# A change to a kernel

A Trainium2 kernel in raw Bass. Each change is traced through the code before it is run; then its result is given, and at the end why.

## The inputs

From the reference program:

~~~python
D_MODEL = 1024
BATCH = 1
SEQ = 512
DEPTH = 2
DEC_BATCH = 8
DEC_SEQ = 8
PAST_LEN = 1024
PAGE_SIZE = 128
HEAD_DIM = 64
POOL_WINDOWS = (2, 4, 8, 16)
POOL_GROUP = D_MODEL // 16
POOL_WIDTH = POOL_GROUP * len(POOL_WINDOWS)
POOL_BUF = max(POOL_WINDOWS) - 1
ATT_WIDTH = 3 * D_MODEL // 8
ATT_HEADS = ATT_WIDTH // HEAD_DIM
DILATED_GROUPS = ((128, 1), (512, 4), (2048, 16))
ATT_BUF = max(w for w, _ in DILATED_GROUPS)
ROPE_DIM = HEAD_DIM // 4
ROPE_THETA = 500000.0
NEG_INF = -1e30
RWKV_WIDTH = 3 * D_MODEL // 8
RWKV_HEADS = RWKV_WIDTH // HEAD_DIM
DECAY_LORA = 64
ICLR_LORA = 64
GATE_LORA = 128
RWKV_PROJ = 3 * RWKV_WIDTH + DECAY_LORA + ICLR_LORA + GATE_LORA
GN_EPS = HEAD_DIM * 1e-5
MIX_WIDTH = POOL_WIDTH + ATT_WIDTH + RWKV_WIDTH
IN_WIDTH = POOL_WIDTH + 3 * ATT_WIDTH + RWKV_PROJ
N_KEYS = 128
N_EXPERTS = N_KEYS * N_KEYS
PEER_HEADS = 8
PEER_TOPK = 16
PEER_QDIM = 256
PEER_BLOCK = 128
RMS_EPS = 1e-6
~~~

The reference program's inputs, by name, type and shape:

~~~text
x_prompt: float32 [1, 512, 1024]
x_sample: float32 [8, 8, 1024]
state_pool: float32 [2, 8, 15, 256]
cache_k: float32 [2, 8, 1024, 6, 64]
cache_v: float32 [2, 8, 1024, 6, 64]
state_shift: float32 [2, 8, 1408]
state_wkv: float32 [2, 8, 6, 64, 64]
norm1_g: float32 [2, 1024]
norm2_g: float32 [2, 1024]
final_g: float32 [1024]
w_in: float32 [2, 1024, 2816]
w_out: float32 [2, 1024, 1024]
pool_w: float32 [2, 4, 64, 64]
pool_scale: float32 [2, 256]
rwkv_mu: float32 [2, 1408]
rwkv_w0: float32 [2, 384]
rwkv_w_up: float32 [2, 64, 384]
rwkv_a0: float32 [2, 384]
rwkv_a_up: float32 [2, 64, 384]
rwkv_g_up: float32 [2, 128, 384]
rwkv_k_k: float32 [2, 384]
rwkv_k_a: float32 [2, 384]
rwkv_r_k: float32 [2, 6, 64]
rwkv_ln_w: float32 [2, 384]
rwkv_ln_b: float32 [2, 384]
peer_wq: float32 [2, 1024, 2048]
peer_subkeys: float32 [2, 8, 2, 128, 128]
peer_u: float32 [2, 16384, 1024]
peer_v: float32 [2, 16384, 1024]
~~~

## The kernel

This version passes the check below. Parts that the changes do not touch are left out, as marked.

~~~python
from contextlib import ExitStack, contextmanager
from collections import namedtuple
import numpy as np
import concourse.bass as bass
from concourse import mybir
F32 = mybir.dt.float32
F32R = mybir.dt.float32r
U32 = mybir.dt.uint32
BF16 = mybir.dt.bfloat16
ALU = mybir.AluOpType
ACT = mybir.ActivationFunctionType
X = mybir.AxisListType.X
# ... lines 13 to 15 left out
KD = D // P
# ... lines 17 to 20 left out
ROWS = [P, P, P, P, TS_]
# ... lines 22 to 24 left out
HEADS = 6
PAIRS = HEADS // 2
# ... lines 27 to 34 left out
CH = 64
NCH = TP_ // CH
# ... lines 37 to 94 left out
        ps = ctx.enter_context(psum(nc, "norm_ps", [P, 4, 4, P], F32))
# ... lines 96 to 174 left out
def project(nc, m, w, blocks, out):
    odd = blocks % 2
    with ExitStack() as ctx:
# ... lines 178 to 180 left out
        ps = ctx.enter_context(psum(nc, "proj_ps", [P, 4, 512], F32))
        with stage(nc, "even_in", "odd_in", "hi", "lo", "made", "copied_lo", "copied_hi") as (block, s):
            landed = (s.even_in, s.odd_in)
            @block.sync
            def _(sp):
# ... lines 186 to 190 left out
                with sp.Fori(0, blocks // 2 - 1) as i:
                    for j in range(2):
                        refill(i, j)
                if odd:
                    refill(blocks // 2 - 1, 0)
            @block.tensor
            def _(pe):
                def body(i, first, js=(0, 1)):
                    for j in js:
                        pe.wait_ge(s.lo, i * 2 + (j + 1))
                        for half in range(2):
                            t = slice(half * HALF, (half + 1) * HALF)
# ... lines 203 to 209 left out
                with pe.Fori(1, blocks // 2) as i:
                    body(i, False)
                if odd:
                    body(blocks // 2, False, (0,))
            @block.scalar
            def _(act):
# ... lines 216 to 220 left out
                def copy(i, j):
                    act.wait_ge(s.made, i * 4 + (2 * j + 1))
                    nc.scalar.activation(out[:, bass.ds(i * 2 + j, 1), 0:HALF],
                                         ps[:, 2 * j:2 * j + 1, 0:HALF], ACT.Copy).then_inc(s.copied_lo, 1)
                split(0, 0, True)
                split(0, 1, True)
                with act.Fori(0, blocks // 2 - 1) as i:
                    for j in range(2):
                        copy(i, j)
                        split(i + 1, j)
                copy(blocks // 2 - 1, 0)
                if odd:
                    split(blocks // 2, 0)
                copy(blocks // 2 - 1, 1)
                if odd:
                    copy(blocks // 2, 0)
            @block.vector
            def _(dve):
# ... lines 239 to 242 left out
                def copy(i, j):
                    dve.wait_ge(s.made, i * 4 + (2 * j + 2))
                    nc.vector.tensor_copy(out[:, bass.ds(i * 2 + j, 1), HALF:T],
                                          ps[:, 2 * j + 1:2 * j + 2, 0:HALF]).then_inc(s.copied_hi, 1)
                split(0, 0)
                split(0, 1)
                with dve.Fori(0, blocks // 2 - 1) as i:
                    for j in range(2):
                        copy(i, j)
                        split(i + 1, j)
                copy(blocks // 2 - 1, 0)
                if odd:
                    split(blocks // 2, 0)
                copy(blocks // 2 - 1, 1)
                if odd:
                    copy(blocks // 2, 0)
# ... lines 259 to 261 left out
        ps = ctx.enter_context(psum(nc, "rope_ps", [P, 4, 512], F32))
# ... lines 263 to 299 left out
class Pooling:
# ... lines 301 to 330 left out
    def means(self, pool, s):
# ... lines 332 to 342 left out
        for x, sums, other, wd in ((xp, self.sums_p, self.other_p, self.WP), (xs, self.sums_s, self.other_s, self.WS)):
            for a in range(2):
                for o in range(2):
                    q = slice(64 * o, 64 * o + 64)
# ... lines 347 to 373 left out
def attend_prompt(nc, m):
    units = [(qt, c) for qt in range(4) for c in range(PAIRS)]
    U = len(units)
    with ExitStack() as ctx:
# ... lines 378 to 387 left out
        with stage(nc, "counts_in", "scored", "maxed", "expd", "normed", "turned", "turned_in", "valued",
# ... lines 389 to 403 left out
            def _(pe):
                def scores(u):
# ... lines 406 to 409 left out
                    for a in range(2):
                        o = slice(64 * a, 64 * a + 64)
# ... lines 412 to 504 left out
def attend_sample(nc, m):
# ... lines 506 to 509 left out
    with ExitStack() as ctx:
# ... lines 511 to 525 left out
        with stage(nc, "counts_in", "k_in0", "k_in1", "v_in0", "v_in1", "q_in", "scored", "maxed", "expd", "turned",
# ... lines 527 to 607 left out
            def _(dve):
# ... lines 609 to 617 left out
                def mask_max(b):
# ... lines 619 to 621 left out
                    for n in range(2):
                        half = slice(n * 512, (n + 1) * 512)
# ... lines 624 to 638 left out
                def collect(b):
                    dve.wait_ge(s.back, b + 1)
                    for h in range(HEADS):
                        c, q = h // 2, slice(64 * (h % 2), 64 * (h % 2) + 64)
# ... lines 643 to 653 left out
def rwkv_prepare(nc, m, r):
    rw = m.proj_rw[:]
    halves = [(c, half, slice(half * HALF, (half + 1) * HALF)) for c in range(PAIRS) for half in range(2)]
    with ExitStack() as ctx:
# ... lines 658 to 668 left out
        ps = ctx.enter_context(psum(nc, "rw_ps", [P, 6, 512], F32))
        with stage(nc, "loaded", "shifted", "stored", "dve_step", "act_step", "gates_in", "w_up", "w_read",
# ... lines 671 to 745 left out
            def _(dve):
# ... lines 747 to 780 left out
                for lo, hi, n, w in ((0, TP_, NCH, CH), (TP_, T, REQ, STEPS)):
# ... lines 782 to 808 left out
def rwkv_tile(nc, m, r, tile, w, masks, chunks):
# ... lines 810 to 812 left out
    step = STEPS if sample else CH
# ... lines 814 to 816 left out
    with ExitStack() as ctx:
# ... lines 818 to 824 left out
        n_m = sb("rt_n", [w, HEADS, 2, w])
        qb = sb("rt_qb", [w, HEADS, w])
        bq = sb("rt_bq", [w, HEADS, 2, w])
        tt = sb("rt_tt", [w, HEADS, w])
# ... lines 829 to 834 left out
        ps = ctx.enter_context(psum(nc, "rt_ps", [P, 8, 512], F32))
        pos = lambda h: (h // 2, 64 * (h % 2))
        strict_incl, neg_strict_incl, neg_lower = masks
        names = ["staged", "v_staged", "turned", "turned_in", "gram", "gram_in", "powers", "powers_in", "folded",
                 "added", "bv_made", "bv_in", "uv_made", "uv_act", "uv_dve", "u_made", "u_in", "vx_in", "o_made",
                 "o_in", "st_made", "st_in", "intra", "dve_step"]
        def move_uv(copy, h):
            c, q = pos(h)
            copy(uv[:, h, :], ps[0:w, h, 64:128])
            return copy(wt[q:q + 64, c, :], ps[q:q + 64, h, 256:256 + w])
        with stage(nc, *names) as (block, s):
            @block.vector
            def _(dve):
# ... lines 848 to 858 left out
                for h in range(HEADS):
                    dve.wait_ge(s.gram, h + 1)
                    st.link(nc.vector.tensor_tensor(n_m[:, h, 0, :], ps[0:w, h, 0:w], neg_strict_incl[0:w, 0, 0:w],
                                                    ALU.mult))
                    nc.vector.tensor_tensor(n_m[:, h, 1, :], ps[0:w, 6 + h % 2, 0:w], neg_lower[0:w, 0:w], ALU.mult)
# ... lines 864 to 866 left out
                    nc.vector.tensor_tensor(tt[:, h, :], n_m[:, h, 0, :], m.ident[0:w, 0:w],
                                            ALU.add).then_inc(s.gram_in, 1)
                for k in range(levels):
                    for h in range(HEADS):
                        dve.wait_ge(s.folded, HEADS * k + h + 1)
                        nc.vector.tensor_tensor(tt[:, h, :], tt[:, h, :], ps[0:w, h, 2 * w:3 * w],
                                                ALU.add).then_inc(s.added, 1)
# ... lines 874 to 877 left out
                if not sample:
                    for n in range(chunks):
                        q = slice(n * CH, (n + 1) * CH)
# ... lines 881 to 930 left out
            def _(act):
                def copy(out, src):
                    return nc.scalar.activation(out, src, ACT.Copy)
                copy(vs[:], r.v[:, :, t]).then_inc(s.v_staged, 1)
                for i in range(4):
                    act.wait_ge(s.turned, i + 1)
                    copy(tok[:, i, :], ps[0:w, 2 + i, 0:H3]).then_inc(s.turned_in, 1)
                for h in range(HEADS):
                    act.wait_ge(s.bv_made, h + 1)
                    copy(bv[:, h, :], ps[0:w, h, 3 * w:3 * w + HD]).then_inc(s.bv_in, 1)
                for k in range(levels):
                    a = slice(0, 2) if k < levels - 1 else slice(1, 2)
                    for h in range(HEADS):
                        act.wait_ge(s.powers, HEADS * k + h + 1)
                        copy(n_m[:, h, a, :], ps[0:w, h, 0:2 * w].rearrange("p (a w) -> p a w", a=2)[:, a, :]
                             ).then_inc(s.powers_in, 1)
                for h in range(ACT_UV):
                    act.wait_ge(s.uv_made, h + 1)
                    move_uv(copy, h).then_inc(s.uv_act, 1)
                for n in range(chunks):
                    q = slice(n * CH, (n + 1) * CH)
                    act.wait_ge(s.o_made, n + 1)
                    for a in range(2):
                        ins = copy(o[q, :, :].rearrange("p (c a) i -> p a c i", a=2)[:, a],
# ... lines 955 to 957 left out
            def _(pe):
                def gram(h):
                    c, q = pos(h)
                    q = slice(q, q + 64)
# ... lines 962 to 986 left out
                for k in range(levels):
                    for h in range(HEADS):
                        if k == 0:
                            pe.wait_ge(s.bv_in, h + 1)
                        else:
                            pe.wait_ge(s.added, HEADS * (k - 1) + h + 1)
                        if k < levels - 1:
                            nc.tensor.matmul(ps[0:w, h, 0:w], n_m[:, h, 1, :], n_m[:, h, 0, :], start=True, stop=True)
                        nc.tensor.matmul(ps[0:w, h, w:2 * w], n_m[:, h, 0, :], n_m[:, h, 1, :],
                                         start=True, stop=True).then_inc(s.powers, 1)
                    for h in range(HEADS):
                        pe.wait_ge(s.powers_in, HEADS * k + h + 1)
                        nc.tensor.matmul(ps[0:w, h, 2 * w:3 * w], n_m[:, h, 1, :], tt[:, h, :],
                                         start=True, stop=True).then_inc(s.folded, 1)
                for h in range(HEADS):
                    c, q = pos(h)
                    pe.wait_ge(s.added, HEADS * (levels - 1) + h + 1)
                    nc.tensor.matmul(ps[0:w, h, 64:128], tt[:, h, :], bv[:, h, :], start=True, stop=True)
                    nc.tensor.matmul(ps[q:q + 64, h, 256:256 + w], tok[:, 0, h * HD:(h + 1) * HD], tt[:, h, :],
# ... lines 1006 to 1008 left out
                if not sample:
                    for n in range(chunks):
                        tc = slice(n * CH, (n + 1) * CH)
                        def by_state(bank, of):
                            for h in range(HEADS):
                                c, q = pos(h)
                                q = slice(q, q + 64)
# ... lines 1016 to 1031 left out
                else:
                    def by_states(h):
                        c, q = pos(h)
                        q, p = slice(q, q + 64), 4 * (h % 2)
# ... lines 1036 to 1038 left out
                        nc.tensor.matmul(ps[0:w, p, :], wt[q, c, :], state, start=True, stop=True)
                        nc.tensor.matmul(ps[0:w, p + 1, :], kr[q, c, 1, :], state, start=True,
                                         stop=True).then_inc(s.u_made, 1)
                    by_states(0)
                    for h in range(HEADS):
                        c, q = pos(h)
                        q, p = slice(q, q + 64), h % 2
                        if h + 1 < HEADS:
                            by_states(h + 1)
                        pe.wait_ge(s.u_in, h + 1)
                        if h >= 2:
                            pe.wait_ge(s.st_in, h - 1)
                        nc.tensor.matmul(ps[q, 4 * p + 2, :], tok[:, 1, h * HD:(h + 1) * HD],
                                         vx[:, p].rearrange("p b i -> p (b i)"), start=True, stop=False)
                        nc.tensor.matmul(ps[q, 4 * p + 2, :], tok[:, 2, h * HD:(h + 1) * HD],
                                         ux[:, p].rearrange("p b i -> p (b i)"), start=False,
                                         stop=True).then_inc(s.st_made, 1)
                    pe.wait_ge(s.o_in, HEADS)
                for h in range(HEADS):
                    out = ps[0:w, 3, h * HD:(h + 1) * HD]
                    nc.tensor.matmul(out, qb[:, h, :], u[:, h, :], start=True, stop=False)
                    ins = nc.tensor.matmul(out, bq[:, h, 1, :], tok[:, 3, h * HD:(h + 1) * HD],
                                           start=False, stop=True)
                ins.then_inc(s.intra, 1)
def rwkv_prompt_tile(nc, m, r, tile):
    t = bass.ds(tile * P, P)
    H3 = HEADS * HD
    NC = P // CH
    LEVELS = CH.bit_length() - 2
    with ExitStack() as ctx:
        def sb(name, shape):
            return ctx.enter_context(sbuf(nc, name, shape, F32))
        kr = sb("rp_kr", [P, PAIRS, 2, P])
        ki, bi = sb("rp_ki", [P, PAIRS, P]), sb("rp_bi", [P, PAIRS, P])
        ke, be, vs = sb("rp_ke", [P, PAIRS, P]), sb("rp_be", [P, PAIRS, P]), sb("rp_vs", [P, PAIRS, P])
        dc = sb("rp_dc", [P, PAIRS, NC])
        tok = sb("rp_tok", [P, 4, H3])
        n_m = sb("rp_n", [P, 2, PAIRS, 2, CH])
        qb, bq = sb("rp_qb", [P, 2, PAIRS, CH]), sb("rp_bq", [P, 2, PAIRS, 2, CH])
        tt = sb("rp_tt", [P, 2, PAIRS, CH])
        bv, uv, u = (sb("rp_" + n, [P, 2, PAIRS, HD]) for n in ("bv", "uv", "u"))
        wt = sb("rp_wt", [P, PAIRS, P])
        o = r.o[:, bass.ds(tile, 1), :].rearrange("p x (c a i) -> p (x a) c i", a=2, c=PAIRS)
        ps = ctx.enter_context(psum(nc, "rp_ps", [P, 8, 512], F32))
        mask = m.chunk_masks
        rows = [slice(n * CH, (n + 1) * CH) for n in range(NC)]
        half = [slice(64 * a, 64 * a + 64) for a in range(2)]
        def blocks(bank, width):
            return ps[:, bank:bank + 2, 0:PAIRS * width].rearrange("p a (c w) -> p a c w", c=PAIRS)
        def wide(x):
            return x.unsqueeze(1).unsqueeze(1).to_broadcast([P, 2, PAIRS, CH])
        with stage(nc, "staged", "v_staged", "gram", "n_made", "tt_made", "bq_made", "turned", "turned_in", "powers",
                   "powers_in", "folded", "added", "bv_made", "bv_in", "uv_made", "wt_made", "uv_in", "wt_in",
                   "u_made", "state_read", "u_in", "st_made", "st_in", "o_made", "o_in", "dve_step") as (block, s):
            @block.vector
            def _(dve):
                st = Steps(dve, s.dve_step)
                nc.vector.tensor_tensor(kr[:, :, 0, :], r.kk[:, :, t], r.prev[:, :, t], ALU.mult)
                nc.vector.tensor_tensor(kr[:, :, 1, :], r.r[:, :, t], r.cum[:, :, t], ALU.mult)
                nc.vector.tensor_tensor(bi[:], r.b[:, :, t], r.inv[:, :, t], ALU.mult).then_inc(s.staged, 1)
                nc.vector.tensor_tensor(ki[:], r.k[:, :, t], r.inv[:, :, t], ALU.mult).then_inc(s.staged, 1)
                nc.vector.tensor_tensor(ke[:], r.k[:, :, t], r.end[:, :, t], ALU.mult)
                nc.vector.scalar_tensor_tensor(out=be[:], in0=r.b[:, :, t], scalar=-1.0, in1=r.end[:, :, t],
                                               op0=ALU.mult, op1=ALU.mult).then_inc(s.staged, 1)
                first = blocks(0, 2 * CH)
                dve.wait_ge(s.gram, 1)
                nc.vector.tensor_tensor(n_m[:, :, :, 0, :], first[:, :, :, 0:CH], wide(mask[:, 2]), ALU.mult)
                nc.vector.tensor_tensor(qb[:], first[:, :, :, CH:2 * CH], wide(mask[:, 3]), ALU.mult)
                dve.wait_ge(s.gram, 2)
                nc.vector.tensor_tensor(n_m[:, :, :, 1, :], blocks(4, CH), wide(mask[:, 4]), ALU.mult).then_inc(s.n_made, 1)
                dve.wait_ge(s.n_made, 1)
                nc.vector.tensor_tensor(tt[:], n_m[:, :, :, 0, :], wide(m.chunk_ident[:]), ALU.add).then_inc(s.tt_made, 1)
                dve.wait_ge(s.gram, 3)
                for a in range(2):
                    ins = nc.vector.tensor_tensor(
                        bq[:, a], ps[:, 2 + a, 0:PAIRS * 2 * CH].rearrange("p (c b w) -> p c b w", c=PAIRS, b=2),
                        mask[:, 0:2].unsqueeze(1).to_broadcast([P, PAIRS, 2, CH]), ALU.mult)
                ins.then_inc(s.bq_made, 1)
                dve.wait_ge(s.tt_made, 1)
                for c in range(PAIRS):
# ... lines 1119 to 1129 stand in the diff
                                                ps[:, 5 + 2 * n, 0:PAIRS * CH].rearrange("p (c w) -> p c w", c=PAIRS))
                ins.then_inc(s.wt_in, 1)
                dve.wait_ge(s.uv_in, 1)
                for n in range(NC):
                    q = rows[n]
                    dve.wait_ge(s.u_made, n + 1)
                    nc.vector.tensor_tensor(u[q], uv[q], blocks(0, HD)[q], ALU.add).then_inc(s.u_in, 1)
                    dve.wait_ge(s.state_read, n + 1)
                    st.link(nc.vector.tensor_tensor(r.state[:], r.state[:],
                                                    dc[:, :, n:n + 1].to_broadcast([P, PAIRS, HD]), ALU.mult))
                    dve.wait_ge(s.st_made, n + 1)
                    nc.vector.tensor_tensor(r.state[:], r.state[:],
                                            ps[:, 6, 0:PAIRS * HD].rearrange("p (c i) -> p c i", c=PAIRS),
                                            ALU.add).then_inc(s.st_in, 1)
                    dve.wait_ge(s.st_in, n + 1)
            @block.scalar
            def _(act):
                def copy(out, src):
                    return nc.scalar.activation(out, src, ACT.Copy)
                copy(vs[:], r.v[:, :, t]).then_inc(s.v_staged, 1)
# ... lines 1150 to 1168 stand in the diff
                    q = rows[n]
                    act.wait_ge(s.o_made, n + 1)
                    copy(o[q], blocks(2, HD)[q]).then_inc(s.o_in, 1)
            @block.tensor
            def _(pe):
                def gram(bank, left, right, width):
                    for c in range(PAIRS):
                        for n in range(NC):
                            for a in range(2):
                                ins = nc.tensor.matmul(ps[rows[n], bank + a, c * width:(c + 1) * width],
                                                       left(half[a], c, rows[n]), right(half[a], c, rows[n]),
                                                       start=True, stop=True)
                    ins.then_inc(s.gram, 1)
                both = lambda q, c, w: kr[q, c, :, w]
                pe.wait_ge(s.staged, 1)
                gram(0, lambda q, c, w: bi[q, c, w], both, 2 * CH)
                gram(4, lambda q, c, w: kr[q, c, 0, w], lambda q, c, w: bi[q, c, w], CH)
                pe.wait_ge(s.staged, 2)
                gram(2, lambda q, c, w: ki[q, c, w], both, 2 * CH)
                pe.wait_ge(s.staged, 3)
                pe.wait_ge(s.v_staged, 1)
                for i, src in enumerate((kr[:, :, 0, :], ke[:], be[:], vs[:])):
                    if i >= 2:
                        pe.wait_ge(s.turned_in, i - 1)
# ... lines 1193 to 1230 stand in the diff
                        for a in range(2):
                            for c in range(PAIRS):
                                h = 2 * c + a
                                for q in rows:
                                    ins = nc.tensor.matmul(ps[q, 6, (a * PAIRS + c) * HD:(a * PAIRS + c + 1) * HD],
# ... lines 1236 to 1244 stand in the diff
                        for n in range(NC):
                            q = rows[n]
                            ins = nc.tensor.matmul(ps[half[a], 5 + 2 * n, c * CH:(c + 1) * CH],
                                                   tok[q, 0, h * HD:(h + 1) * HD], tt[q, a, c, :], start=True, stop=True)
                ins.then_inc(s.wt_made, 1)
                pe.wait_ge(s.bv_in, 1)
                for a in range(2):
                    for c in range(PAIRS):
                        for q in rows:
                            ins = nc.tensor.matmul(ps[q, 4, (a * PAIRS + c) * HD:(a * PAIRS + c + 1) * HD],
                                                   tt[q, a, c, :], bv[q, a, c, :], start=True, stop=True)
                ins.then_inc(s.uv_made, 1)
                pe.wait_ge(s.wt_in, 1)
                for n in range(NC):
                    q = rows[n]
                    def by_state(bank, left, closed):
                        for c in range(PAIRS):
                            for a in range(2):
                                ins = nc.tensor.matmul(ps[q, bank + a, c * HD:(c + 1) * HD], left(half[a], c),
                                                       r.state[half[a], c, :], start=closed or c == 0, stop=closed)
                        return ins
                    if n:
                        pe.wait_ge(s.st_in, n)
                    by_state(0, lambda p, c: wt[p, c, q], True).then_inc(s.u_made, 1)
                    if n:
                        pe.wait_ge(s.o_in, n)
                    by_state(2, lambda p, c: kr[p, c, 1, q], False).then_inc(s.state_read, 1)
                    pe.wait_ge(s.u_in, n + 1)
                    pe.wait_ge(s.state_read, n + 1)
                    for c in range(PAIRS):
                        for a in range(2):
                            h = 2 * c + a
                            out = ps[half[a], 6, c * HD:(c + 1) * HD]
                            nc.tensor.matmul(out, tok[q, 1, h * HD:(h + 1) * HD], tok[q, 3, h * HD:(h + 1) * HD],
                                             start=True, stop=False)
                            ins = nc.tensor.matmul(out, tok[q, 2, h * HD:(h + 1) * HD], u[q, a, c, :],
                                                   start=False, stop=True)
                    ins.then_inc(s.st_made, 1)
                    for c in range(PAIRS):
                        for a in range(2):
                            h = 2 * c + a
                            out = ps[q, 2 + a, c * HD:(c + 1) * HD]
                            nc.tensor.matmul(out, qb[q, a, c, :], u[q, a, c, :], start=False, stop=False)
                            ins = nc.tensor.matmul(out, bq[q, a, c, 1, :], tok[q, 3, h * HD:(h + 1) * HD],
                                                   start=False, stop=c == PAIRS - 1)
                    ins.then_inc(s.o_made, 1)
def rwkv_out(nc, m, r):
    NHT = NT * HEADS
    with ExitStack() as ctx:
        osq = ctx.enter_context(sbuf(nc, "ro_sq", [P, NHT, HD], F32))
        stat = ctx.enter_context(sbuf(nc, "ro_stat", [P, 4, NHT], F32))
        ps = ctx.enter_context(psum(nc, "ro_ps", [P, PAIRS, 2, 512], F32))
        o = r.o[:].rearrange("p n (h i) -> p (n h) i", h=HEADS)
        wide = lambda n: stat[:, n, :].unsqueeze(2).to_broadcast([P, NHT, HD])
        with stage(nc, "stored", "centred", "squared", "varied", "rooted", "normed", "back", "scaled",
                   "dve_step") as (block, s):
            @block.sync
            def _(sp):
                sp.dma_start(m.dram.p_wkv[m.l], r.state[:]).then_inc(s.stored, 16)
                sp.dma_start(m.dram.s_wkv[m.l], r.states[:]).then_inc(s.stored, 16)
                sp.wait_ge(s.stored, 32)
            @block.vector
            def _(dve):
                st = Steps(dve, s.dve_step)
                st.link(nc.vector.tensor_reduce(stat[:, 0, :], o, X, ALU.add))
                st.link(nc.vector.tensor_scalar(stat[:, 0, :], stat[:, 0, :], -1.0 / HD, None, ALU.mult))
                nc.vector.tensor_tensor(o, o, wide(0), ALU.add).then_inc(s.centred, 1)
                dve.wait_ge(s.squared, 1)
                st.link(nc.vector.tensor_reduce(stat[:, 1, :], osq[:], X, ALU.add))
                nc.vector.tensor_scalar(stat[:, 1, :], stat[:, 1, :], 1.0 / HD, GN_EPS, ALU.mult,
                                        ALU.add).then_inc(s.varied, 1)
                dve.wait_ge(s.rooted, 1)
                st.link(nc.vector.reciprocal(stat[:, 3, :], stat[:, 2, :]))
                nc.vector.tensor_tensor(o, o, wide(3), ALU.mult).then_inc(s.normed, 1)
                for c in range(PAIRS):
                    out = m.mixed[:, 5 + c, :]
                    dve.wait_ge(s.scaled, c + 1)
                    st.link(nc.vector.tensor_tensor(out, out, r.bonus[:, c, :], ALU.add))
                    nc.vector.tensor_tensor(out, out, r.g[:, c, :], ALU.mult)
            @block.scalar
            def _(act):
# ... lines 1326 to 1329 left out
                for c in range(PAIRS):
                    act.wait_ge(s.back, c + 1)
                    for part, t in ((0, slice(0, TP_)), (1, slice(TP_, T))):
# ... lines 1333 to 1336 left out
            def _(pe):
                pe.wait_ge(s.normed, 1)
                for c in range(PAIRS):
                    for i, rows in enumerate(ROWS):
                        ins = nc.tensor.transpose(ps[:, c, i // 4, (i % 4) * P:(i % 4) * P + rows],
                                                  r.o[0:rows, i, c * P:(c + 1) * P], m.ident[0:rows, 0:rows])
# ... lines 1343 to 1361 left out
def mix_out(nc, m):
    with ExitStack() as ctx:
# ... lines 1364 to 1368 left out
        ps = ctx.enter_context(psum(nc, "out_ps", [P, 8, 512], F32))
        with stage(nc, "loaded0", "loaded1", "hi", "lo", "made", "added") as (block, s):
            loaded = (s.loaded0, s.loaded1)
            @block.sync
            def _(sp):
                for n in range(2):
                    q = slice(4 * n, 4 * n + 4)
# ... lines 1376 to 1383 left out
            def _(pe):
                def products(n, k):
                    i, half, rows = n // 2, n % 2, ROWS[n // 2]
                    t, c = slice(i * P, i * P + rows), slice(half * 512, (half + 1) * 512)
                    return three_passes(nc, ps[0:rows, n % 8, :], x_hi[:, k, t], x_lo[:, k, t],
# ... lines 1389 to 1395 left out
                for n in range(8, 2 * NT):
                    pe.wait_ge(s.added, n - 7)
# ... lines 1398 to 1401 left out
            def _(dve):
# ... lines 1403 to 1407 left out
                for n in range(2 * NT):
                    i, half, rows = n // 2, n % 2, ROWS[n // 2]
                    dve.wait_ge(s.made, n + 1)
                    hh = m.h[0:rows, i, half * 512:(half + 1) * 512]
                    nc.vector.tensor_tensor(hh, hh, ps[0:rows, n % 8, :], ALU.add).then_inc(s.added, 1)
# ... lines 1413 to 1433 left out
        ins = nc.vector.tensor_tensor(
            r.cand[:, :, at:at + n].rearrange("p i (a b) -> p i a b", b=width),
            r.top[:, :, 0, lo:hi].unsqueeze(3).to_broadcast([P, NT, hi - lo, width]),
            r.top[:, :, 1, 0:width].unsqueeze(2).to_broadcast([P, NT, hi - lo, width]), ALU.add)
# ... lines 1438 to 1461 left out
        ins = nc.vector.tensor_tensor(r.eq[:, n], r.slot[:, n].unsqueeze(1).to_broadcast([P, TOPK, NT * TOPK]),
                                      r.slots[:], ALU.is_equal)
    return ins
def route(nc, m, r, i1T, i2T, gT):
    with ExitStack() as ctx:
# ... lines 1467 to 1500 left out
        with stage(nc, *names) as (block, s):
# ... lines 1502 to 1525 left out
            def _(pe):
                def queries(h):
# ... lines 1528 to 1530 left out
                    for j in range(2):
                        for half in range(2):
                            t = slice(half * HALF, (half + 1) * HALF)
# ... lines 1534 to 1553 left out
                def early(n):
                    f, e, half = n // 4, (n // 2) % 2, n % 2
                    t = slice(half * HALF, (half + 1) * HALF)
                    c = slice(e * P, (e + 1) * P)
# ... lines 1558 to 1583 left out
            def _(act):
# ... lines 1585 to 1602 left out
                for h in range(PH):
# ... lines 1604 to 1617 left out
                    for n in range(3):
                        c = slice(4 * n, min(4 * n + 4, 2 * NT))
# ... lines 1620 to 1680 left out
            def _(dve):
                L = Steps(dve, s.dve_step).link
# ... lines 1683 to 1714 left out
def gates(nc, m, i1T, i2T, gT):
# ... lines 1716 to 1721 left out
    with ExitStack() as ctx:
# ... lines 1723 to 1728 left out
        ps = ctx.enter_context(psum(nc, "g_ps", [P, 4, TB, P], F32))
# ... lines 1730 to 1732 left out
        with stage(nc, *names) as (block, s):
# ... lines 1734 to 1760 left out
            def _(pe):
                def early(f, j, b):
                    e, half = b // 8, (b // 4) % 2
                    t = slice(half * HALF, (half + 1) * HALF)
                    c = slice(e * P, (e + 1) * P)
# ... lines 1766 to 1797 left out
            def _(act):
                def hot(batch, slot):
# ... lines 1800 to 1806 left out
                    for j in range(ACT_TB):
                        t = slice(batch * TB + j, batch * TB + j + 1)
# ... lines 1809 to 1875 left out
def experts(nc, m):
    NR = NG - EARLY
    with ExitStack() as ctx:
# ... lines 1879 to 1891 left out
        names = ["u_in0", "u_in1", "v_in0", "v_in1", "g_in0", "g_in1", "kept", "uh", "ul", "vh", "vl", "h_made",
                 "gelud", "gated", "ah", "al", "out_made", "added", "zeroed", "early_in0", "early_in1"]
        with stage(nc, *names) as (block, s):
# ... lines 1895 to 1934 left out
            def _(pe):
                def first_product(g, j, first=False):
                    if not first:
                        pe.wait_ge(s.ul, g + 1)
                    for e in range(EG):
                        if not first:
                            pe.wait_ge(s.gelud, g * EG + (e - 1))
                        for half in range(2):
                            t = slice(half * HALF, (half + 1) * HALF)
                            c = slice(e * P, (e + 1) * P)
# ... lines 1945 to 1948 left out
                def second_product(g, j, first=False):
                    pe.wait_ge(s.al, g * EG + EG)
                    pe.wait_ge(s.vl, g + 1)
                    for n in range(KD):
                        if not (first and n < 2):
                            pe.wait_ge(s.added, g * KD + (n - 1))
                        for half in range(2):
                            t = slice(half * HALF, (half + 1) * HALF)
                            c = slice(n * P, (n + 1) * P)
# ... lines 1958 to 1970 left out
                def late_product(g, j, first=False):
                    pe.wait_ge(s.al, g * EG + EG)
                    pe.wait_ge(s.vl, g + 1)
                    for n in range(KD):
                        if not (first and n in (2, 3)):
                            pe.wait_ge(s.added, g * KD + (n - (1 if first and n < 2 else 3)))
                        for half in range(2):
                            t = slice(half * HALF, (half + 1) * HALF)
                            c = slice(n * P, (n + 1) * P)
# ... lines 1980 to 2030 left out
            def _(dve):
# ... lines 2032 to 2039 left out
                def add(g, ns, late=False):
                    for n in ns:
# ... lines 2042 to 2044 left out
                        nc.vector.tensor_tensor(a, a, o[:, :, 0:HALF], ALU.add).then_inc(s.added, 1)
# ... lines 2046 to 2093 left out
        ps = op[:, :, :, :].rearrange("p a b c -> p (a b) c")
        with stage(nc, "turned", "added") as (block, s):
            @block.tensor
            def _(pe):
                for n in range(2 * NT):
                    i, rows = n // 2, ROWS[n // 2]
                    if n >= 4:
                        pe.wait_ge(s.added, n - 3)
                    for q in range(4):
                        ins = nc.tensor.transpose(ps[0:rows, n % 4, q * P:(q + 1) * P],
                                                  acc[:, 4 * (n % 2) + q, i * P:i * P + rows], m.ident[:])
                    ins.then_inc(s.turned, 1)
            @block.vector
            def _(dve):
                for n in range(2 * NT):
                    i, rows = n // 2, ROWS[n // 2]
                    dve.wait_ge(s.turned, n + 1)
                    hh = m.h[0:rows, i, (n % 2) * 512:(n % 2 + 1) * 512]
                    nc.vector.tensor_tensor(hh, hh, ps[0:rows, n % 4, :], ALU.add).then_inc(s.added, 1)
# ... lines 2113 to 2148 left out
def program(nc, d):
# ... lines 2150 to 2152 left out
    with ExitStack() as ctx:
# ... lines 2154 to 2166 left out
        with nc.Fori(0, LAYERS) as l:
            m.l = l
            with ExitStack() as mixer:
# ... lines 2170 to 2176 left out
                m.chunk_masks, m.chunk_ident = mb("chunk_masks", [P, 5, CH]), mb("chunk_ident", [P, CH])
                m.masks_prompt = (mk[:, 0, 0:2], mk[:, 0, 2:4], mk[:, 0, 4])
                m.masks_sample = (mk[:, 1, 0:2], mk[:, 1, 2:4], mk[:, 1, 4])
                with ExitStack() as pb:
                    m.proj_rw = pb.enter_context(sbuf(nc, "proj_rw", [P, NB_RW, T], F32))
                    with ExitStack() as pa:
                        m.proj = pa.enter_context(sbuf(nc, "proj", [P, BR, T], F32))
                        m.v_tok = pa.enter_context(sbuf(nc, "v_tok", [P, NT, HEADS * HD], F32))
                        with ExitStack() as rp:
# ... lines 2186 to 2188 left out
                            chunks = [slice(n * CH, (n + 1) * CH) for n in range(P // CH)]
# ... lines 2190 to 2225 left out
def _constants():
# ... lines 2227 to 2231 left out
    reset[:, 0:TP_:CH] = 0
# ... lines 2233 to 2236 left out
    for n, w in enumerate((CH, STEPS)):
# ... lines 2238 to 2275 left out
def _layouts(i):
    i = {k: np.asarray(v) for k, v in i.items()}
    L = LAYERS
# ... lines 2279 to 2283 left out
    blocks = lambda w: cc(w.reshape(L, KD, P, -1, P).transpose(0, 3, 2, 1, 4))
    a["w_in"], a["peer_wq"] = blocks(i["w_in"]), blocks(i["peer_wq"])
# ... lines 2286 to 2323 left out
def _returned(o):
    L = LAYERS
# ... lines 2326 to 2346 left out
~~~

## The check

Each version is built for the chip and then run in the instruction-level simulator with its race detector on. The run must end, and the outputs must be finite and agree with the reference within bounds. A version can fail by a data race, a semaphore race, a deadlock, NaN or inf, wrong values, a read of memory that it has not written, or a refusal by the build. The simulator fills memory that was never written with NaN and refuses most reads of bytes that still belong to an earlier tile.

## Change 1, to the kernel above

~~~diff
--- before.py
+++ after.py
@@ -1119,11 +1119,9 @@
                     nc.vector.tensor_copy(dc[:, c, :].unsqueeze(2),
                                           r.cum[:, c, t].rearrange("p (n w) -> p n w", w=CH)[:, :, CH - 1:CH])
                 for k in range(LEVELS):
-                    for a in range(2):
-                        dve.wait_ge(s.folded, 2 * k + a + 1)
-                        nc.vector.tensor_tensor(tt[:, a], tt[:, a],
-                                                ps[:, 2 + a, 0:PAIRS * CH].rearrange("p (c w) -> p c w", c=PAIRS),
-                                                ALU.add).then_inc(s.added, 1)
+                    dve.wait_ge(s.folded, k + 1)
+                    nc.vector.tensor_tensor(tt[:], tt[:], blocks(2, CH), ALU.add).then_inc(s.added, 1)
+                    dve.wait_ge(s.added, k + 1)
                 dve.wait_ge(s.wt_made, 1)
                 for n in range(NC):
                     ins = nc.vector.tensor_copy(wt[:, :, rows[n]],
@@ -1150,19 +1148,19 @@
                 for i in range(4):
                     act.wait_ge(s.turned, i + 1)
                     copy(tok[:, i, :], ps[:, 6 + i % 2, 0:H3]).then_inc(s.turned_in, 1)
-                def power(k, a):
-                    act.wait_ge(s.powers, 2 * k + a + 1)
-                    b = slice(0, 2) if k < LEVELS - 1 else slice(1, 2)
-                    copy(n_m[:, a, :, b, :], ps[:, a, 0:PAIRS * 2 * CH].rearrange("p (c b w) -> p c b w", c=PAIRS, b=2)
-                         [:, :, b, :]).then_inc(s.powers_in, 1)
+                def power(k):
+                    act.wait_ge(s.powers, k + 1)
+                    if k < LEVELS - 1:
+                        copy(n_m[:].rearrange("p a c b w -> p a (c b w)"), ps[:, 0:2, 0:PAIRS * 2 * CH]
+                             ).then_inc(s.powers_in, 1)
+                    else:
+                        copy(n_m[:, :, :, 1, :], blocks(0, 2 * CH)[:, :, :, CH:2 * CH]).then_inc(s.powers_in, 1)
                 act.wait_ge(s.tt_made, 1)
-                power(0, 0)
-                power(0, 1)
+                power(0)
                 act.wait_ge(s.bv_made, 1)
                 copy(bv[:].rearrange("p a c i -> p (a c i)"), ps[:, 6, 0:H3]).then_inc(s.bv_in, 1)
                 for k in range(1, LEVELS):
-                    for a in range(2):
-                        power(k, a)
+                    power(k)
                 act.wait_ge(s.uv_made, 1)
                 copy(uv[:].rearrange("p a c i -> p (a c i)"), ps[:, 4, 0:H3]).then_inc(s.uv_in, 1)
                 for n in range(NC):
@@ -1193,38 +1191,36 @@
                     for c in range(PAIRS):
                         ins = nc.tensor.transpose(ps[:, 6 + i % 2, c * P:(c + 1) * P], src[:, c, :], m.ident[:])
                     ins.then_inc(s.turned, 1)
-                def square(k, a):
+                def square(k):
                     if k == 0:
                         pe.wait_ge(s.n_made, 1)
                     else:
-                        pe.wait_ge(s.powers_in, 2 * (k - 1) + a + 1)
+                        pe.wait_ge(s.powers_in, k)
                     for c in range(PAIRS):
                         for b in range(2):
                             if k == LEVELS - 1 and b == 0:
                                 continue
-                            for n in range(NC):
-                                q = rows[n]
-                                ins = nc.tensor.matmul(ps[q, a, (2 * c + b) * CH:(2 * c + b + 1) * CH],
-                                                       n_m[q, a, c, 1 - b, :], n_m[q, a, c, b, :], start=True, stop=True)
+                            for a in range(2):
+                                for q in rows:
+                                    ins = nc.tensor.matmul(ps[q, a, (2 * c + b) * CH:(2 * c + b + 1) * CH],
+                                                           n_m[q, a, c, 1 - b, :], n_m[q, a, c, b, :],
+                                                           start=True, stop=True)
                     ins.then_inc(s.powers, 1)
-                def fold(k, a):
-                    pe.wait_ge(s.powers_in, 2 * k + a + 1)
+                def fold(k):
+                    pe.wait_ge(s.powers_in, k + 1)
                     if k == 0:
                         pe.wait_ge(s.tt_made, 1)
                         pe.wait_ge(s.bq_made, 1)
                     else:
-                        pe.wait_ge(s.added, 2 * (k - 1) + a + 1)
+                        pe.wait_ge(s.added, k)
                     for c in range(PAIRS):
-                        for n in range(NC):
-                            q = rows[n]
-                            ins = nc.tensor.matmul(ps[q, 2 + a, c * CH:(c + 1) * CH], n_m[q, a, c, 1, :], tt[q, a, c, :],
-                                                   start=True, stop=True)
+                        for a in range(2):
+                            for q in rows:
+                                ins = nc.tensor.matmul(ps[q, 2 + a, c * CH:(c + 1) * CH], n_m[q, a, c, 1, :],
+                                                       tt[q, a, c, :], start=True, stop=True)
                     ins.then_inc(s.folded, 1)
                 for k in range(LEVELS):
-                    square(k, 0)
-                    if k:
-                        fold(k - 1, 1)
-                    square(k, 1)
+                    square(k)
                     if k == 0:
                         pe.wait_ge(s.turned_in, 4)
                         pe.wait_ge(s.bq_made, 1)
@@ -1236,9 +1232,10 @@
                                                            bq[q, a, c, 0, :], tok[q, 3, h * HD:(h + 1) * HD],
                                                            start=True, stop=True)
                         ins.then_inc(s.bv_made, 1)
-                    fold(k, 0)
-                fold(LEVELS - 1, 1)
-                pe.wait_ge(s.added, 2 * LEVELS)
+                    else:
+                        fold(k - 1)
+                fold(LEVELS - 1)
+                pe.wait_ge(s.added, LEVELS)
                 for c in range(PAIRS):
                     for a in range(2):
                         h = 2 * c + a
~~~

### Trace

1. Diff, hunk by hunk.
- Hunk 1 (vector): five rounds of two adds, `tt[:, a]` from bank `2 + a`, become five adds of `tt[:]` from `blocks(2, CH)`, banks 2 and 3. `s.folded` is waited at `k + 1`, `s.added` goes up once per k, and a self wait on `s.added` is new.
- Hunk 2 (scalar): `power(k, a)` becomes `power(k)`, one copy of banks 0 and 1 into `n_m`. It waits `s.powers` at `k + 1` and increments `s.powers_in` once.
- Hunk 3 (tensor): `square(k)` writes banks 0 and 1 for both a, waiting `s.powers_in` at `k`. `fold(k)` writes banks 2 and 3, waiting `s.powers_in` at `k + 1` and `s.added` at `k`. The loop now starts with `square(k)`, and `fold(k - 1, 1)` between the two squares is gone.
- Hunk 4 (tensor): the end of the loop body becomes `else: fold(k - 1)`, then `fold(LEVELS - 1)` after the loop, and a wait for `s.added` at `LEVELS`.

2. Counts. `CH` is 64, so `CH.bit_length() - 2` is 7 - 2 = 5, and k runs 0 to 4. `s.powers` gets 5 increments, `s.powers_in` 5, `s.folded` 5, `s.added` 5. The highest waits are powers 5, powers_in 5, folded 5 and added 5. All are reached.

3. Can the waits form a cycle? Tensor order is square(0), bv products, square(1), fold(0), square(2), fold(1), square(3), fold(2), square(4), fold(3), fold(4). square(0) needs `n_made` 1. Scalar power(0) needs `tt_made` 1 and powers 1, and gives powers_in 1. The bv products need `turned_in` 4, which scalar gives before power(0), then give `bv_made`. square(1) needs powers_in 1. fold(0) gives folded 1, vector gives added 1. square(2) needs powers_in 2, given by power(1), which needs powers 2 and `bv_made`. fold(1) needs added 1. fold(4) needs powers_in 5 and added 4. Every wait points to something earlier, so there is no deadlock.

4. New operands. `n_m` is [128, 2, 3, 2, 64]; `n_m[:].rearrange("p a c b w -> p a (c b w)")` is [128, 2, 384], matching `ps[:, 0:2, 0:384]`. The matmul column `(2 * c + b) * CH` has the same order (c, b, w), so the data land right. The last copy has [128, 2, 3, 64] on both sides. `tt[:]` and `blocks(2, CH)` are both [128, 2, 3, 64], and fold column `c * CH` agrees. Vector has one PSUM input and one SBUF input, within the rule of at most one PSUM tensor input on the Trainium skill's page "PSUM — Partial Sum Buffer". All data are fp32. These close.

5. PSUM banks 0 and 1. Vector reads them for `first` before `n_made`; square(0) waits `n_made` 1. The n_made increment sits on a later vector instruction of the same queue, which the skill calls strict FIFO. square(k) for k >= 1 waits powers_in k, whose increment is on the copy that reads both banks. No overlap of square(k) with power(k - 1) is left. While power(k) reads banks 0 and 1, the tensor queue has only fold(k - 1) in banks 2 and 3. Closed.

6. PSUM banks 2 and 3. fold(0) waits `bq_made` 1, after vector's read of the bq products. fold(k) waits added k, whose increment is on the add reading both banks. The add waits folded k + 1, on fold(k)'s last matmul, and the matmuls complete in program order. Closed. `tt` is likewise guarded: fold(k) reads it after added k, and the add overwrites it after folded k + 1.

7. `n_m` is the remaining shared buffer. Readers: square(k) reads b = 0 and b = 1, fold(k) reads `n_m[q, a, c, 1, :]`. Writer: scalar power(k). The value that fold(k - 1) needs was written by power(k - 1) and must survive until fold(k - 1) ends. Question: what keeps power(k) from writing before that?

8. Trip k = 1 by hand. After power(0), powers_in is 1. Tensor runs square(1), whose last matmul carries `ins.then_inc(s.powers, 1)`, making powers 2. Only then come fold(0)'s 12 matmuls, reading `n_m[q, a, c, 1, :]`. Scalar has passed `act.wait_ge(s.bv_made, 1)`, which was incremented before square(1), and copied `bv`. Its next lines are `act.wait_ge(s.powers, k + 1)` with the value 2, then the copy into all of `n_m`. The wait is met when square(1) finishes, and fold(0) is still ahead of or inside its 12 matmuls. Nothing scalar waits on is incremented by fold(0): `s.folded` is waited only by vector, and `s.added` only by vector and tensor.

9. Could fold(0) be ordered through another path? It waits powers_in 1, tt_made 1 and bq_made 1, all met by then, and all of them order the write of power(0) before fold(0), not fold(0) before power(1). Being later on the tensor queue than square(1) gives nothing in that direction either. So the scalar write of `n_m[:, :, :, 1, :]` and the tensor read of the same bytes are unordered.

10. The former order for comparison: a = 0 had fold(k, 0) ahead of square(k + 1, 0), and a = 1 had `fold(k - 1, 1)` ahead of `square(k, 1)`. So powers for a half implied that the earlier fold of that half had completed. The change puts square(k) for both halves ahead of fold(k - 1), and the implication is lost.

11. Middle trip k = 3: square(3) raises powers to 4, power(3) may rewrite `n_m`, and fold(2) waits for powers_in 3 and added 2. Same hole, widened if the add is late. Last trip k = 4: power(4) writes only b = 1, which is exactly what fold(3) reads. fold(4) itself waits powers_in 5 and no later power follows, so it is safe.

12. Remaining places. `tt` for the uv and wt products follows `pe.wait_ge(s.added, LEVELS)`. `by_state(0, ...)` writes banks 0 and 1 after powers_in 5 was waited in fold(4). `by_state(2, ...)` writes banks 2 and 3 after added 5. These are guarded.

13. Weighing. The only fault is the write of `n_m` by power(k) against the read by fold(k - 1), for k = 1 to 4, first at k = 1. It lacks an ordering on every schedule, and the two accesses become ready nearly together. Wrong values could follow from it, but the race detector should meet the unordered pair first. The forecast is a data race on SBUF.

Verdict before the run: it fails with a data race (chance of passing: 3 in 100).

### Result

The version failed with a data race.

~~~text
RaceCondition: Single-core race (core 0)
WRITE(rp_n_194) without proper synchronization with prior op READ(rp_n_194) which is PE instruction #1650, but this WRITE is only synchronized with PE instructions through #1649.
Prior Instruction I-3301 :  PE Matmult wait:S[bq_made_208]>=1 out=[dt.float32@rp_ps_202_set+1024:[[4096, 64], [1, 64]]] in=[dt.float32@rp_tt_197_set:[[384, 64], [1, 64]], dt.float32@rp_n_194_set+64:[[768, 64], [1, 64]]] start_tensor_calc=True stop_tensor_calc=True tile_size=(64, 64) tile_position=(0, 0) 
Current Instruction I-3153 : ACT Activation wait:S[powers_211]>=2 out=[dt.float32@rp_n_194_set:[[768, 128], [1, 768]]] in=[dt.float32@rp_ps_202_set:[[4096, 128], [512, 2], [1, 384]], 0, 1, 0] func=ActivationFunctionType.Copy  update:S[powers_in_212]++1
~~~

## Trying a fix

Step 8 found it: the ACT write of `rp_n_194`, waiting `powers_211` at 2, is ordered through PE #1649, `square(1)`'s last matmul, but the reader, `fold(0)`, starts at #1650. The repair must put `fold(k - 1)` ahead of `square(k)`'s increment; no extra semaphore is needed.

~~~diff
--- before.py
+++ after.py
@@ -1221,4 +1221,6 @@
                     ins.then_inc(s.folded, 1)
                 for k in range(LEVELS):
+                    if k:
+                        fold(k - 1)
                     square(k)
                     if k == 0:
@@ -1233,6 +1235,4 @@
                                                            start=True, stop=True)
                         ins.then_inc(s.bv_made, 1)
-                    else:
-                        fold(k - 1)
                 fold(LEVELS - 1)
                 pe.wait_ge(s.added, LEVELS)
~~~

With `fold(k - 1)` issued first, `s.powers` at `k + 1` implies that its reads of `n_m` are complete, since matmuls complete in order. The counts stay at five each. The fold now also stands before `square(k)`, but its waits, `powers_in` at k and `added` at k - 1, come from `power(k - 1)` and the add of fold k - 2, so no cycle arises. `bv_made` still precedes `fold(0)`. The remaining risk is a fault that the first race hid. Chance of passing: 95 in 100.

The patched version passed the check.

The run confirms that issuing `fold(k - 1)` before `square(k)` removes the reported race; the patched version was not run on a chip. This cures the fault and keeps the merged steps. It gives up `power(k)` on the scalar engine running beside `fold(k - 1)`. The forecast's "its waits, `powers_in` at k and `added` at k - 1" fails at k = 1: `fold(0)` waits for `tt_made` and `bq_made`, not `added`. Its "must" is too strong: for k >= 1, `act.wait_ge(s.folded, k)` before the copy of `power(k)` would also order the read before the write. That was not run. The printed lines show no other place to mend.

## Why change 1 failed

Engines are ordered only through semaphores, as the Trainium skill's architecture page states. Matmuls complete in program order, by its PSUM page. Before the change each half's earlier fold stood ahead of the square that released its copy.

A chip is exposed too: `fold(k - 1)` could multiply by the next power, and for k >= 2 it also waits for a vector add while `power(k)` is free to write. Not run.

The trace in hindsight. Steps 8 and 9 decided it, and step 10 names what protected the passing kernel.

Step 5 is false at one trip: "the tensor queue has only fold(k - 1) in banks 2 and 3". At k = 0 no such fold exists; the bv products into bank 6 may run then. Its conclusion about banks 0 and 1 holds.

Step 7 lists readers of `n_m` without vector's `tt` add, which reads b = 0; `act.wait_ge(s.tt_made, 1)` covers it. It also names only scalar as a writer, though vector's two mask products write `n_m` first; `n_made` covers those.

Step 9 is false where it says that all three waits of `fold(0)` order the write of `power(0)` before it. Only `powers_in` does; `tt_made` and `bq_made` are incremented by vector and say nothing of that write. Its conclusion holds.

The failing run settles only the k = 1 pair; k = 2 to 4 follow from the same lines, and the patched version orders them too. Its pass supports steps 2 and 4 in the simulator. The tensor order of step 3 is that of the failing version, so that version's freedom from deadlock rests on the trace alone.

To carry over. When per-half semaphore steps are merged and matmul groups reordered, check for each overwrite of a shared SBUF operand that every matmul still reading the old value is ordered before the write, as by being issued no later than some matmul whose increment the writer waits for, directly or through other waits.
